# A change to a kernel

A Trainium2 kernel in raw Bass. Each change is traced through the code before it is run; then its result is given, and at the end why.

## The inputs

From the reference program:

~~~python
D_MODEL = 1024
BATCH = 1
SEQ = 256
DEPTH = 1
N_MEM = 256
MEM_HEADS = 4
MEM_HEAD_DIM = 128
MEM_WIDTH = MEM_HEADS * MEM_HEAD_DIM
GDN_HEADS = 4
GDN_HEAD_DIM = 128
GDN_WIDTH = GDN_HEADS * GDN_HEAD_DIM
GDN_CONV = 4
GDN_CHUNK = 64
CONV_WIDTH = 512
SHORT_CONV = 3
N_BRANCH = 3
N_EXPERTS = 32
TOP_K = 4
D_FF_EXPERT = 1024
SWIGLU_LIMIT = 7.0
SWIGLU_ALPHA = 1.702
MOE_BLOCK = 256
LN_EPS = 1e-5
RMS_EPS = 1e-6
DEEPNORM_ALPHA = (2 * DEPTH) ** 0.25
DEEPNORM_BETA = (8 * DEPTH) ** -0.25
IN_SPLIT_SIZES = (3 * GDN_WIDTH, GDN_HEADS, GDN_HEADS, GDN_WIDTH,
                  CONV_WIDTH, CONV_WIDTH, CONV_WIDTH, MEM_WIDTH, N_BRANCH * D_MODEL)
D_IN_PROJ = 3 * GDN_WIDTH + 2 * GDN_HEADS + GDN_WIDTH + 3 * CONV_WIDTH + MEM_WIDTH + N_BRANCH * D_MODEL
kernel_name = 'hybrid_gdn_shortconv_memxattn_moe_deepnorm'
_drawn_inputs = setup_inputs
def setup_inputs(seed: int = 0) -> dict:
    key = jax.random.key(seed)
    ks = jax.random.split(key, 24)
    f32 = jnp.float32
    L = DEPTH
    def nrm(k, shape, scale):
        return jax.random.normal(k, shape, f32) * scale
    dt = jnp.exp(jax.random.uniform(ks[7], (L, GDN_HEADS), f32, float(np.log(1e-3)), float(np.log(1e-1))))
    return {
        'x': nrm(ks[0], (BATCH, SEQ, D_MODEL), 1.0),
        'mem': nrm(ks[1], (BATCH, N_MEM, D_MODEL), 1.0),
        'ln0_g': 1.0 + nrm(ks[2], (D_MODEL,), 0.02),
        'ln0_b': nrm(ks[3], (D_MODEL,), 0.02),
        'w_in': nrm(ks[4], (L, D_MODEL, D_IN_PROJ), D_MODEL ** -0.5),
        'conv_qkv': nrm(ks[5], (L, GDN_CONV, 3 * GDN_WIDTH), GDN_CONV ** -0.5),
        'conv_mix': nrm(ks[6], (L, SHORT_CONV, CONV_WIDTH), SHORT_CONV ** -0.5),
        'a_log': jnp.log(jax.random.uniform(ks[8], (L, GDN_HEADS), f32, 1.0, 16.0)),
        'dt_bias': dt + jnp.log(-jnp.expm1(-dt)),
        'gdn_norm': 1.0 + nrm(ks[9], (L, GDN_HEAD_DIM), 0.02),
        'w_mem_kv': nrm(ks[10], (L, D_MODEL, 2 * MEM_WIDTH), D_MODEL ** -0.5),
        'w_br': nrm(ks[11], (L, N_BRANCH, GDN_WIDTH, D_MODEL), GDN_WIDTH ** -0.5),
        'w_o': nrm(ks[12], (L, D_MODEL, D_MODEL), DEEPNORM_BETA * D_MODEL ** -0.5),
        'ln1_g': 1.0 + nrm(ks[13], (L, D_MODEL), 0.02),
        'ln1_b': nrm(ks[14], (L, D_MODEL), 0.02),
        'w_router': nrm(ks[15], (L, D_MODEL, N_EXPERTS), D_MODEL ** -0.5),
        'b_router': nrm(ks[16], (L, N_EXPERTS), 0.01),
        'w_gate_up': nrm(ks[17], (L, N_EXPERTS, D_MODEL, 2 * D_FF_EXPERT), D_MODEL ** -0.5),
        'b_gate_up': nrm(ks[18], (L, N_EXPERTS, 2 * D_FF_EXPERT), 0.01),
        'w_down': nrm(ks[19], (L, N_EXPERTS, D_FF_EXPERT, D_MODEL), DEEPNORM_BETA * D_FF_EXPERT ** -0.5),
        'b_down': nrm(ks[20], (L, N_EXPERTS, D_MODEL), 0.01),
        'ln2_g': 1.0 + nrm(ks[21], (L, D_MODEL), 0.02),
        'ln2_b': nrm(ks[22], (L, D_MODEL), 0.02),
    }
def setup_inputs(seed=0):
    import zlib
    import numpy as np
    out = dict(_drawn_inputs(seed))
    spreads = {}
    factors = {'gdn_norm': 4.293,
     'b_router': 2.933,
     'b_gate_up': 8.0,
     'b_down': 8.0,
     'ln2_g': 2.751,
     'ln2_b': 2.828}
    for name, (base, spread) in spreads.items():
        noise = np.random.default_rng([zlib.crc32(name.encode()), seed]).standard_normal(out[name].shape)
        drawn = base * np.exp(spread * noise) if base else spread * noise
        out[name] = __import__('jax').numpy.asarray(drawn.astype(out[name].dtype))
    for name, factor in factors.items():
        out[name] = (out[name] * factor).astype(out[name].dtype)
    return out
~~~

## The kernel

This version passes the check below. Parts that the changes do not touch are left out, as marked.

~~~python
from contextlib import ExitStack
import concourse.bass as bass
from concourse import mybir
F32 = mybir.dt.float32
F32R = mybir.dt.float32r
I32 = mybir.dt.int32
U32 = mybir.dt.uint32
BF16 = mybir.dt.bfloat16
ALU = mybir.AluOpType
ACT = mybir.ActivationFunctionType
AX = mybir.AxisListType
P = 128
D = 1024
T = 256
NT = T // P
KD = D // P
H = 4
DH = 128
W = H * DH
NMEM = 256
CHUNK = 64
NPB = NT * H
# ... lines 23 to 29 left out
SLOT = 4096
RAW = 3
PIECE = SLOT // 4
SPLITS = 3
# ... lines 34 to 40 left out
RMS_EPS = 1e-6
ALPHA = 2 ** 0.25
LIMIT = 7.0
SWIGLU_ALPHA = 1.702
NOT_HERE = 1000.0
BIG = 1e30
C_QKV, C_AB = 0, 3 * W
C_Z = C_AB + 2 * H
C_XC, C_GB, C_GC, C_QM = C_Z + W, C_Z + 2 * W, C_Z + 3 * W, C_Z + 4 * W
C_GL = C_Z + 5 * W
# ... lines 51 to 63 stand in the diff
    + ["olen", "onorm"]
)
def mixer_schedule():
    order = [("memT", 0), ("prep", 0), ("memT", 1), ("prep", 1), ("memT", 2), ("memT", 3)]
    order += [("ln stats", t) for t in range(NT)] + [("prep", 2), ("prep", 3)] + [("ln root", t) for t in range(NT)]
# ... lines 69 to 87 stand in the diff
        order += [attention.pop(0)]
        order += [("g", s) for s in g[:2 if len(g) > KD - n else 1]]
        g = g[2 if len(g) > KD - n else 1:]
    assert not g and not attention
    for b in (2, 1, 0):
        order += [("gate", b, n) for n in range(KD)] if b < 2 else []
        for n in range(KD):
            order += [("br", b, n)]
            if b == 0:
                order += [("sum hi", n)] + ([("sum", n - 1)] if n else [])
            if b == 2:
                order += {0: [("g", "olen")], 3: [("g", "onorm")]}.get(n, [])
        order += [("sum", KD - 1)] if b == 0 else []
        order += [("ya", 0)] if b == 2 else []
    order += [("wo", 0, t) for t in range(NT)]
    order += [("wo", 1, 0), ("ln", 1, 0), ("wo", 1, 1), ("ln", 1, 1), ("x1T", 0, 0), ("x1T", 0, 1)]
    order += [("x1T", 1, 0), ("x1T", 1, 1), ("logits", 0), ("logits", 1)]
    order += [("rank", 0)]
# ... lines 106 to 108 left out
    for s in order:
# ... lines 110 to 127 left out
def hybrid_layer(nc, x, mem, ln0_g, ln0_b, w_in, conv_qkv, conv_mix, a_log, dt_bias, gdn_norm,
                 w_mem_kv, w_br, w_o, ln1_g, ln1_b, w_router, b_router, w_gate_up, b_gate_up,
                 w_down, b_down, ln2_g, ln2_b, out):
    with ExitStack() as ctx:
        def sb(name, shape, dt=F32, scope=ctx):
            return scope.enter_context(nc.sbuf_tensor(name, shape, dt))
        def sem(name):
            return ctx.enter_context(nc.semaphore(name))
# ... lines 136 to 138 left out
        ROW_B, N_ROWS = ROW_G + KD, ROW_G + 2 * KD
        ps = [ctx.enter_context(nc.psum_tensor(f"bank{n}", [P, 512], F32)) for n in range(8)]
        class Space:
            def __init__(self, tensor, size):
                self.tensor, self.size, self.used = tensor, size, 0
            def at(self, start, *shape):
# ... lines 145 to 152 left out
            def new(self, *shape):
                a, n = self.at(self.used, *shape), 1
                for k in shape:
                    n *= k
                self.used += n
                return a
        hx = sb("hx", [P, NT, D])
        raw01 = sb("raw", [P, 2, SLOT])
        ident = sb("ident", [P, P])
        ones = sb("ones", [P, P])
        before = sb("before", [P, P])
# ... lines 164 to 167 left out
        tiny = Space(sb("tiny", [P, 172]), 172)
        ln_stats = [[tiny.new(6) for _ in range(2)] for _ in range(NT)]
        ln_mv, ln_std, ln_rstd = tiny.new(NT, 2), tiny.new(NT), tiny.new(NT)
        eps_ln, eps_rms = tiny.new(1), tiny.new(1)
        pre_g, beta = tiny.new(NT, H), tiny.new(NT, H)
        gb_o = tiny.used
        t_a, t_b, t_c = tiny.new(NT, H), tiny.new(NT, H), tiny.new(NT, H)
        gb_cols = tiny.at(gb_o, 2, KD)
# ... lines 176 to 186 stand in the diff
        raw = [raw01[:, 0, :], raw01[:, 1, :], e.new(SLOT)]
        R = 1024
        o_pad = e.used; e.new(3 * R)
        squares = e.at(o_pad, 2 * H, T)
        T1, LTs = e.at(o_pad, NPB, CHUNK), [e.at(o_pad + R, NPB, CHUNK), e.at(o_pad + 2 * R, NPB, CHUNK)]
        nq, o_tok = e.at(o_pad, H, 2 * T), e.at(o_pad + 2 * R, NT, W)
        o_qkv = e.used; qkvT = e.new(12, T)
        qT, kT, vT = qkvT[:, 0:H, :], qkvT[:, H:2 * H, :], qkvT[:, 2 * H:3 * H, :]
        u_tok = e.at(o_qkv + R, NT, W)
        kbe, vbeta = e.at(o_qkv + R, NPB, P), e.at(o_qkv + 2 * R, NPB, P)
        o_eb = e.used; expg = e.new(NPB, P)
        state, vnew = e.at(o_eb, H, DH), e.at(o_eb + W, H, DH)
        LT = e.new(NPB, P)
        blocks = e.at(e.used, LEVELS + 1, P)
        kend = e.new(NPB, P)
        zs, qm, kmT = e.new(H, T), e.new(H, T), e.new(H, NMEM)
        assert e.used >= 4 * SLOT
        vm = e.new(NT, W)
        decayT_o = e.used; decayT = e.new(NPB, P)
        yaT = e.at(decayT_o, H, T)
        o_gb = e.used; gb, xc = e.new(H, T), e.new(H, T)
        first_gates = e.at(o_gb, KD, T)
# ... lines 209 to 224 left out
        block_upper, block_ones, negmask = (sb(n, [P, P], scope=early) for n in ("block_upper", "block_ones", "negmask"))
# ... lines 226 to 280 left out
        h_turned, h_split = sem("h_turned"), sem("h_split")
# ... lines 282 to 290 left out
        bank_free = [sem(f"bank_free{n}") for n in range(BANKS)]
        bank_hi = sem("bank_hi")
        x1_added = sem("x1_added")
        consts, pads = sem("consts"), sem("pads")
        cols_turned, cols_ready = sem("cols_turned"), sem("cols_ready")
        pool_chain, dve_chain, act_chain = sem("pool_chain"), sem("dve_chain"), sem("act_chain")
        ln_var, ln_root, ln_done = sem("ln_var"), sem("ln_root"), sem("ln_done")
# ... lines 298 to 304 stand in the diff
        ya_ready, ya_hi, ya_split = sem("ya_ready"), sem("ya_hi"), sem("ya_split")
        sum_ready, sum_hi = sem("sum_ready"), sem("sum_hi")
        r_max, r_exp, r_mask, r_sel, r_cols, r_items, r_turned = (sem(n) for n in (
            "r_max", "r_exp", "r_mask", "r_sel", "r_cols", "r_items", "r_turned"))
        moe_consts = sem("moe_consts")
        onehots, gathered, tokens_in = sem("onehots"), sem("gathered"), sem("tokens_in")
        rows_copied, x_turned, tokens_cut = sem("rows_copied"), sem("x_turned"), sem("tokens_cut")
# ... lines 312 to 342 left out
        def piece_views(q):
            n, j = q // 4, q % 4
            kind = MIXER_SLOTS[n][0]
            flat, hi, lo = raw[n % RAW], w_hi[:, q % SPLITS, :], w_lo[:, q % SPLITS, :]
            if kind == "br":
                k, src = H, flat.rearrange("p (k n) -> p k n", k=H)[:, :, 2 * P * j:2 * P * (j + 1)]
            elif kind in ("kv", "wo"):
                k, src = 2, flat.rearrange("p (k n) -> p k n", k=KD)[:, 2 * j:2 * j + 2, :]
            else:
                k, src = KD, flat.rearrange("p (k n) -> p k n", k=KD)[:, :, P * j:P * (j + 1)]
            return src, hi.rearrange("p (k n) -> p k n", k=k), lo.rearrange("p (k n) -> p k n", k=k)
        def as_f32(a):
            return a.bitcast(F32)
        GP, GD, GA = {}, {}, {}
        gp = gd = ga = 0
# ... lines 358 to 366 stand in the diff
        CHUNK_ROWS = [slice(CHUNK * n, CHUNK * (n + 1)) for n in range(P // CHUNK)]
        def act_gdn(act, name):
            a = nc.scalar
            if name == "decay":
                act.wait_ge(g_dve, GD["decay"])
                for n in range(2):
                    a.activation(expg[:, H * n:H * n + H, :].rearrange("p a b -> p (a b)"), ps[4 + n][:, :], ACT.Exp)
                a.activation(bexp, gcum, ACT.Exp).then_inc(g_act, 1)
                a.activation(kend_s, kend_s, ACT.Exp).then_inc(g_act, 1)
# ... lines 376 to 386 stand in the diff
                for p in range(NPB):
                    ins = a.activation(kend[:, p, :], ps[4 + p // 4][:, (p % 4) * P:(p % 4 + 1) * P], ACT.Copy,
                                       scale=kend_s[:, p // H, p % H:p % H + 1])
                ins.then_inc(g_act, 1)
            elif name.startswith("lx") and name != "lx0":
                act.wait_ge(g_pe, GP[name])
                a.copy(T1.rearrange("p a b -> p (a b)"), ps[4][:, :]).then_inc(g_act, 1)
            elif name == "kcum":
                act.wait_ge(g_pe, GP[name])
                for s, rows in enumerate(CHUNK_ROWS):
                    a.mul(nq_tiles[:, :, :, 3 * CHUNK * s:3 * CHUNK * s + CHUNK],
                          ps[4 + s][:, :].rearrange("p (t h n) -> p t h n", t=NT, h=H), -1.0)
                a.copy(nq_tiles[:, :, :, CHUNK:3 * CHUNK], qT.rearrange("p h (t n) -> p t h n", t=NT)).then_inc(g_act, 1)
            elif name.startswith("state"):
                c = int(name[5:])
                rows = CHUNK_ROWS[1 - c % 2]
                act.wait_ge(g_pe, GP[name])
# ... lines 404 to 410 stand in the diff
            mm, tr = nc.tensor.matmul, nc.tensor.transpose
            def out4(n):
                return ps[4 + n // 4][:, (n % 4) * P:(n % 4 + 1) * P]
            def spread(a, t, n):
                return a[:, t, n:n + 1].broadcast_to([P, P])
            def out_c(b, rows, p):
# ... lines 417 to 449 stand in the diff
                for p in range(NPB):
                    for rows in CHUNK_ROWS:
                        ins = mm(out_c(6, rows, p), chunk_T(kT, p)[:, rows], chunk_T(qT, p)[:, rows], start=True, stop=True)
            elif name == "tokens":
                pe.wait_ge(g_dve, GD["scores"])
                for p in range(NPB):
                    tr(out4(p), chunk_T(kT, p), ident[:])
                for p in range(NPB):
                    ins = tr(out4(NPB + p), chunk_T(vT, p), ident[:])
            elif name.startswith("lx"):
                n = int(name[2:])
                pe.wait_ge(g_pool, n + 1)
                pe.wait_ge(g_dve, GD["tokens"] if n == 0 else GD["lx0"] if n == 1 else GD[f"xlx{n - 1}"])
                pe.wait_ge(g_act, GA["tokens"])
                for p in range(NPB):
                    for rows in CHUNK_ROWS:
                        ins = mm(out_c(4, rows, p), LTs[n % 2][rows, p, :], ident[rows, rows] if n == 0 else X[rows, p, :],
                                 start=True, stop=True)
            elif name.startswith("xlx"):
                n = int(name[3:])
                pe.wait_ge(g_act, GA[f"lx{n}"])
                for p in range(NPB):
                    for rows in CHUNK_ROWS:
                        ins = mm(out_c(4, rows, p), T1[rows, p, :], XT[rows, p, :], start=True, stop=True)
                if n < LEVELS - 1:
                    for p in range(NPB):
                        for rows in CHUNK_ROWS:
                            ins = mm(out_c(6, rows, p), XT[rows, p, :], T1[rows, p, :], start=True, stop=True)
            elif name == "kcum":
                pe.wait_ge(g_dve, GD[f"xlx{LEVELS - 1}"])
                for p in range(NPB):
                    for s, rows in enumerate(CHUNK_ROWS):
                        mm(out_c(4 + s, slice(0, P), p), kbe[rows, p, :], XT[rows, p, :], start=True, stop=True)
                for p in range(NPB):
# ... lines 484 to 486 left out
            elif name == "vnew0":
                return
            elif name.startswith("vnew"):
                c = int(name[4:])
                pe.wait_ge(g_act, GA[f"state{c - 1}"])
                pe.wait_ge(g_dve, GD[f"state{c - 1}"])
                for h in range(H):
                    ins = mm(ps[6][:, h * DH:(h + 1) * DH], nq[:, h, c * P:(c + 1) * P], state[:, h, :],
                             start=(h == 0), stop=False, skip_group_check=True)
            elif name.startswith("state"):
                c = int(name[5:])
                t, rows, others = c // 2, CHUNK_ROWS[c % 2], CHUNK_ROWS[1 - c % 2]
                pe.wait_ge(g_dve, GD[f"vnew{c}"])
                new = vnew if c else u_tok[:, 0, :].rearrange("p (h n) -> p h n", h=H)
                for h in range(H):
                    ins = mm(ps[6][others, h * DH:(h + 1) * DH], decayTc[rows, t * H + h, :], new[rows, h, :],
                             start=(c == 0 and h == 0), stop=True, skip_group_check=True)
                if c < T // CHUNK - 1:
                    for h in range(H):
                        ins = mm(ps[5][:, h * DH:(h + 1) * DH], kend[rows, t * H + h, :], new[rows, h, :], start=True, stop=True)
            elif name == "olen":
                return
            elif name == "olen":
                return
            elif name == "onorm":
                pe.wait_ge(g_dve, GD["olen"])
                for t in range(NT):
                    for h in range(H):
                        n = h * NT + t
                        ins = tr(out4(n), o_tok[:, t, h * DH:(h + 1) * DH], ident[:])
            ins.then_inc(g_pe, 1)
        def dve_gdn(v, name, step):
            d = nc.vector
# ... lines 520 to 556 stand in the diff
                for rows in CHUNK_ROWS:
                    step(d.tensor_tensor(LTc[rows], LTc[rows], decayT[rows, :, rows], ALU.mult))
                for rows in CHUNK_ROWS:
                    d.tensor_tensor(decayTc[rows], decayT[rows, :, rows], ps[6][rows, :].rearrange("p (a n) -> p a n", a=NPB), ALU.mult)
                qv = qT.rearrange("p h (t n) -> p t h n", t=NT)
                ev = expg.rearrange("p (t h) n -> p t h n", t=NT)
                for t in range(NT):
                    ins = d.tensor_tensor(qv[:, t, :, :], qv[:, t, :, :], ev[:, t, :, :], ALU.mult)
                ins.then_inc(g_dve, 1)
            elif name == "tokens":
                v.wait_ge(g_pe, GP[name])
# ... lines 568 to 570 left out
                for t in range(NT):
                    scaled(vbeta, 6 + t, t, beta)
                v.wait_ge(g_act, GA[name])
                for t in range(NT):
                    ins = scaled(kbe, 4 + t, t, bexp)
                ins.then_inc(g_dve, 1)
            elif name == "lx0":
                v.wait_ge(g_pool, 1)
                d.tensor_tensor(XT, ident_8, LTs[0], ALU.subtract)
                v.wait_ge(g_pe, GP[name])
                d.tensor_tensor(X, ident_8, ps[4][:, :].rearrange("p (a n) -> p a n", a=NPB), ALU.subtract).then_inc(g_dve, 1)
            elif name.startswith("xlx"):
                v.wait_ge(g_pe, GP[name])
# ... lines 584 to 587 left out
                ins.then_inc(g_dve, 1)
            elif name == "kcum":
                v.wait_ge(g_pe, GP[name])
                for t in range(NT):
                    ins = d.tensor_copy(u_tok[:, t, :], ps[6 + t][:, :])
                ins.then_inc(g_dve, 1)
            elif name in ("vnew0", "state3"):
                return
            elif name.startswith("vnew"):
                c = int(name[4:])
                rows = CHUNK_ROWS[c % 2]
                v.wait_ge(g_pe, GP[name])
                d.tensor_tensor(flat(vnew)[rows, :], u_tok[rows, c // 2, :], ps[6][rows, :], ALU.add).then_inc(g_dve, 1)
            elif name.startswith("state"):
                c = int(name[5:])
                v.wait_ge(g_pe, GP[name])
                for h in range(H):
                    o = ps[5][:, h * DH:(h + 1) * DH]
                    if c == 0:
                        ins = d.tensor_copy(state[:, h, :], o)
                    else:
                        ins = d.scalar_tensor_tensor(out=state[:, h, :], in0=state[:, h, :],
                                                     scalar=chunk_decay[:, (c // 2) * H + h, c % 2:c % 2 + 1],
                                                     in1=o, op0=ALU.mult, op1=ALU.add)
                ins.then_inc(g_dve, 1)
                v.wait_ge(g_dve, GD[name])
            elif name == "olen":
# ... lines 615 to 621 stand in the diff
                                ALU.mult).then_inc(g_dve, 1)
            elif name == "onorm":
                v.wait_ge(g_pe, GP[name])
                for n in range(2):
                    for s in range(2):
                        def half(a, s):
                            return a.rearrange("p (m s n) -> p m s n", s=2, n=CHUNK)[:, :, s, :]
                        cols = slice(512 * n, 512 * n + 512)
                        ins = d.scalar_tensor_tensor(out=half(flat(yaT)[:, cols], s), in0=half(ps[4 + n][:, :], 1 - s),
                                                     scalar=small_cols[:, ROW_NORM:ROW_NORM + 1], in1=half(flat(zs)[:, cols], s),
                                                     op0=ALU.mult, op1=ALU.mult)
                ins.then_inc(ya_ready, 1)
        def wait_copied(eng, kind, count):
            units = [u for u in UNITS if u[0] == kind][:count]
            for b in range(BANKS):
                turns = [turn_of(u) for u in units if bank_of(u) == b]
                if turns:
                    eng.wait_ge(bank_free[b], max(turns))
        def wait_sums(eng, count):
            for c in range(max(0, count - BANKS), count):
                eng.wait_ge(bank_free[bank_of(("br", 0, c))], turn_of(("br", 0, c)))
        def prep_lo(eng, ops, q, who):
            if lo_engine(q) == who:
                src, hi, lo = piece_views(q)
                eng.wait_ge(split_hi, q + 1)
                ops.tensor_tensor(lo, src, as_f32(hi), ALU.subtract).then_inc(split_lo[who], 1)
        def slot_dma(sp, n, j=0):
            kind, c = MIXER_SLOTS[n]
            dst = raw[n % RAW]
            if kind == "br":
                dst, src = dst.rearrange("p (k n) -> p k n", k=H), w_br[0, c].rearrange("(k p) n -> p k n", p=P)
            else:
                m = {"kv": w_mem_kv, "in": w_in, "wo": w_o}[kind][0]
                dst = dst.rearrange("p (k n) -> p k n", k=KD)
                src = m.rearrange("(k p) n -> p k n", p=P)[:, :, c:c + W]
            if n >= RAW:
                raw_spent(sp, n - RAW)
            if kind == "kv":
                sp.dma_start(dst[:, 2 * j:2 * j + 2, :], src[:, 2 * j:2 * j + 2, :]).then_inc(piece_in[4 * n + j], 16)
            else:
                sp.dma_start(dst, src).then_inc(raw_in[n % RAW], 16)
# ... lines 663 to 667 left out
        def chunk_dma(sp, c, gu, dn, dst, landed):
            if c < 4:
                src = gu[4 * P * (c // 2):4 * P * (c // 2 + 1), :].rearrange("(p k) n -> p (k n)", k=4)
                src = src[:, SLOT * (c % 2):SLOT * (c % 2 + 1)]
            else:
                src = dn[4 * P * (c - 4):4 * P * (c - 3), :].rearrange("(p k) n -> p (k n)", k=4)
            sp.dma_start(dst, src).then_inc(landed, 16)
# ... lines 675 to 683 left out
        def chunk_spent(eng, m, items=0):
            i, c = items + m // EC, m % EC
            if c == 3:
                eng.wait_ge(gu_done, i + 1)
            elif c == 5:
                eng.wait_ge(down_done, i + 1)
            else:
                eng.wait_ge(chunks_used, 4 * i + (c + 1 if c < 3 else 4))
# ... lines 692 to 695 left out
        def _(sp):
            def bcast(dst, src, done):
                sp.dma_start(dst, src).then_inc(done, 16)
# ... lines 699 to 784 left out
        def _(pool):
            chain = [0]
            def step(ins):
                chain[0] += 1
                ins.then_inc(pool_chain, 1)
                pool.wait_ge(pool_chain, chain[0])
            eng = nc.gpsimd
# ... lines 792 to 795 left out
            eng.memset(eps_rms, RMS_EPS).then_inc(consts, 1)
            eng.memset(upad[:, :, 0:2], 0.0).then_inc(pads, 1)
# ... lines 798 to 809 left out
            def decay_masks():
# ... lines 811 to 814 left out
                eng.tensor_scalar(negmask[:], block_upper[:], -1.0, BIG, ALU.add, ALU.mult).then_inc(consts, 1)
            def level_mask_of(n):
                step(eng.tensor_tensor(level_mask[:, n, :], blocks[:, n + 1, :], blocks[:, n, :], ALU.subtract))
                step(eng.affine_select(out=level_mask[:, n, :], in_=level_mask[:, n, :], pattern=[[1, P]],
                                       compare_op=ALU.is_gt, fill=0.0, base=0, channel_multiplier=-1))
            def chunk_masks():
                for rows in CHUNK_ROWS:
                    step(eng.tensor_copy(chunk_ident[rows, :], ident[rows, rows]))
                    step(eng.tensor_copy(chunk_mask[rows, :, :], level_mask[rows, :, rows]))
# ... lines 824 to 826 left out
            MASK_LEVEL = {("g", "tokens"): 0}
            MASK_LEVEL.update({("g", f"lx{n - 1}"): n for n in range(1, LEVELS)})
            for s in SCHEDULE:
                if s[0] == "prep":
                    prep_lo(pool, eng, s[1], "pool")
                    if s[1] == 1:
                        block_masks(range(4, LEVELS + 1))
                    if s[1] == 3:
                        decay_masks()
                    if s[1] in LEVEL_AFTER:
# ... lines 837 to 842 stand in the diff
                        pool.wait_ge(g_dve, GD["scores"])
                    if n >= 2:
                        pool.wait_ge(g_pe, GP[f"lx{n - 2}"])
                    if n == 2:
                        pool.wait_ge(g_dve, GD["lx0"])
                    m = chunk_mask[:, n:n + 1, :].broadcast_to([P, NPB, CHUNK])
                    eng.tensor_tensor(LTs[n % 2], LTc, m, ALU.mult).then_inc(g_pool, 1)
            wait_sums(pool, KD)
            eng.iota(slot_iota.rearrange("p (a b) -> p a b", b=CAP), pattern=[[0, 2], [1, CAP]], base=-int(NOT_HERE),
                     channel_multiplier=0, allow_small_or_imprecise_dtypes=True)
            step(eng.iota(part_iota, pattern=[[0, P]], base=0, channel_multiplier=1,
                          allow_small_or_imprecise_dtypes=True))
            for r in range(1, 4):
                step(eng.tensor_scalar(part_iota[NE * r:NE * (r + 1), :], part_iota[NE * r:NE * (r + 1), :], float(-NE * r),
                                       None, ALU.add))
            eng.iota(e_iota, pattern=[[1, NE]], base=0, channel_multiplier=0,
                     allow_small_or_imprecise_dtypes=True)
            eng.memset(ranks, NOT_HERE)
            eng.memset(weights, 0.0)
            eng.memset(ids, 0.0).then_inc(moe_consts, 1)
        @block.scalar
        def _(act):
            chain = [0]
            a = nc.scalar
            def step(ins):
                chain[0] += 1
                ins.then_inc(act_chain, 1)
                act.wait_ge(act_chain, chain[0])
            def ln_root_of(n, t):
                act.wait_ge(ln_var, NT * n + t + 1)
                a.activation(ln_std[:, t:t + 1], ln_mv[:, t, 1:2], ACT.Sqrt, bias=eps_ln[:, 0:1]).then_inc(ln_root, 1)
            def bank(u, n=T):
                return ps[bank_of(u)][:, 0:n]
            def silu(n):
                act.wait_ge(bank_free[bank_of(("qkv", n))], turn_of(("qkv", n)))
                a.activation(qkvT[:, n, :], qkvT[:, n, :], ACT.Silu).then_inc(silu_done, 1)
            act.wait_ge(consts, 2)
            a.activation(ln_std[:, 0:1], eps_ln, ACT.Sqrt)
            for s in SCHEDULE:
# ... lines 882 to 885 left out
                if kind == "prep":
# ... lines 887 to 895 left out
                    src, hi, _ = piece_views(q)
                    a.copy(hi, src).then_inc(split_hi, 1)
# ... lines 898 to 917 left out
                elif kind == "qkv":
# ... lines 919 to 921 left out
                    a.activation(qkvT[:, s[1], :], bank(s), ACT.Copy,
                                 scale=small_cols[:, 36 + s[1]:37 + s[1]]).then_inc(first_tap, 1)
# ... lines 924 to 927 left out
                elif kind == "decay functions":
                    act.wait_ge(bank_free[bank_of(("abT", 0))], turn_of(("abT", 0)))
# ... lines 930 to 936 left out
                    a.activation(t_b, t_b, ACT.Ln, bias=1.0).then_inc(ab_act, 1)
                elif kind == "z":
                    a.activation(zs[:, s[1], :], bank(s), ACT.Silu).then_inc(free, 1)
                elif kind == "xc":
                    a.copy(xc[:, s[1], :], bank(s)).then_inc(free, 1)
                elif kind == "gb":
                    a.copy(gb[:, s[1], :], bank(s)).then_inc(free, 1)
                elif kind == "qm":
                    a.copy(qm[:, s[1], :], bank(s)).then_inc(free, 1)
                    if s[1] == 0:
                        act.wait_ge(yb_ready, 1)
                        wait_copied(act, "vm", 2)
                        a.copy(src_hi[:, H:2 * H, :], xc).then_inc(yb_hi, 1)
                elif kind == "score":
                    act.wait_ge(att_max, s[1] + 1)
                    for t in range(NT):
                        ins = a.activation(probs[:, s[1], t, :], ps[bank_of(s)][:, t * T:(t + 1) * T], ACT.Exp,
                                           bias=s_neg[:, s[1], t:t + 1], scale=DH ** -0.5,
# ... lines 955 to 979 left out
                elif kind == "x1T":
                    t, j = s[1:]
                    if j == 0:
                        for k in range(4):
                            ins = a.activation(x1T[:, k, t * P:(t + 1) * P], ps[bank_of(s)][:, k * P:(k + 1) * P],
                                               ACT.Identity, scale=small_cols[:, ROW_G + k:ROW_G + k + 1],
                                               bias=small_cols[:, ROW_B + k:ROW_B + k + 1])
                        ins.then_inc(free, 1)
                elif kind == "logits" and s[1] == 1:
                    for t in range(NT):
                        act.wait_ge(r_max, t + 1)
                        a.activation(el[:, t, :], logits[:, t, :], ACT.Exp, bias=r_neg[:, t:t + 1])
                        a.activation(top_e[:, t, 0:TOPK], top_v[:, t, 0:TOPK], ACT.Exp,
                                     bias=r_neg[:, t:t + 1], accum_out=r_sum[:, t:t + 1]).then_inc(r_exp, 1)
# ... lines 994 to 998 left out
            def item(i):
                copy_rows(i + 1)
                act.wait_ge(gate_cut, i + 1)
                a.activation(sig1, gate1, ACT.Sigmoid, scale=SWIGLU_ALPHA).then_inc(sig_done, 1)
# ... lines 1003 to 1017 left out
        def _(pe):
            mm = nc.tensor.matmul
            tr = nc.tensor.transpose
            def piece(q):
                pe.wait_ge(split_lo[lo_engine(q)], lo_count(q))
                _, hi, lo = piece_views(q)
# ... lines 1024 to 1028 left out
            def project(s, rhs_hi, rhs_lo, c=0, nk=KD):
                hi, lo = piece(PIECES_OF[s][-1])
                for k in range(nk):
                    if s == ("qkv", 0) and k % 4 == 0:
                        pe.wait_ge(h_split, 3 + k // 4)
# ... lines 1034 to 1056 left out
            def project_rows(s, lhs_hi, lhs_lo, sums=False, apart=False):
                both = [s, s[:-1] + (1,)]
                order = [(j, t) for j in range(4) for t in range(NT)]
                if sums:
                    order = [(j, t) for t in range(NT) for j in (0, 1)] + order[4:]
                if apart:
                    order = order[:4] + [(j, t) for t in range(NT) for j in (2, 3)]
# ... lines 1064 to 1090 left out
            for s in SCHEDULE:
# ... lines 1092 to 1094 left out
                if kind == "cols":
                    pe.wait_ge(rows_in, 80)
                    tr(ps[3][:, 0:N_ROWS], small_rows[:, :], ident[0:N_ROWS, 0:N_ROWS]).then_inc(cols_turned, 1)
# ... lines 1098 to 1130 left out
                elif kind == "abT":
                    pe.wait_ge(bank_free[bank_of(("ab", 0))], turn_of(("ab", 0)))
# ... lines 1133 to 1137 left out
                elif kind == "score":
                    wait_copied(pe, "qm", s[1] + 1)
# ... lines 1140 to 1196 left out
            def bias():
# ... lines 1198 to 1331 left out
        def _(v):
            d = nc.vector
            chain = [0]
            def step(ins):
                chain[0] += 1
                ins.then_inc(dve_chain, 1)
                v.wait_ge(dve_chain, chain[0])
            def half_stats(t, c):
                return d.bn_stats(ln_stats[t][c], hx[:, t, 512 * c:512 * c + 512])
            def variance(t):
                d.bn_aggr(ln_mv[:, t, :], tiny.at(12 * t, 12)).then_inc(ln_var, 1)
# ... lines 1343 to 1369 left out
            for s in SCHEDULE:
# ... lines 1371 to 1403 left out
                if kind == "log decay":
# ... lines 1405 to 1407 left out
                    d.tensor_tensor(g_log, t_c, ea.rearrange("p (a h) -> p a h", a=1).broadcast_to([P, NT, H]),
                                    ALU.mult).then_inc(g_dve_scal, 1)
# ... lines 1410 to 1432 left out
                if kind == "hT":
# ... lines 1434 to 1437 left out
                    d.tensor_tensor(lo, ps[4 + 2 * t + j][:, :].rearrange("p (a b) -> p a b", b=P), as_f32(hi),
                                    ALU.subtract).then_inc(h_split, 1)
# ... lines 1440 to 1444 left out
                if kind in ("memT", "ym"):
                    hi_parts += 1
                    v.wait_ge(bank_hi, hi_parts)
                    if kind == "memT":
                        hi, lo = (p[:, 2 * s[1]:2 * s[1] + 2, :] for p in (src_hi, src_lo))
                        src = bk[:, :].rearrange("p (a b) -> p a b", a=2)
                    else:
                        hi, lo = (p[:, s[1], :] for p in (src_hi, src_lo))
                        src = bk[:, 0:T]
                    d.tensor_tensor(lo, src, as_f32(hi), ALU.subtract).then_inc(free, 1)
                elif kind == "qkv":
                    c = s[1]
                    o = qkvT[:, c, :]
                    v.wait_ge(first_tap, c + 1)
                    for back in range(1, 4):
                        tap = 12 * (3 - back) + c
                        ins = d.scalar_tensor_tensor(out=o[:, back:T], in0=bk[:, 0:T - back], scalar=small_cols[:, tap:tap + 1],
                                                     in1=o[:, back:T], op0=ALU.mult, op1=ALU.add)
# ... lines 1463 to 1471 stand in the diff
                elif kind == "abT":
                    full()
                    v.wait_ge(adt_in, 32)
                    ab = bk[:, 0:NT * 2 * H].rearrange("p (t n) -> p t n", t=NT)
                    for t in range(NT):
                        step(d.tensor_tensor(pre_g[:, t, :], ab[:, t, 0:H], adt[:, 1, :], ALU.add))
                    d.tensor_copy(beta, ab[:, :, H:2 * H]).then_inc(free, 1)
                elif kind == "gc":
                    full()
                    if s[1] == 0:
                        wait_copied(v, "xc", 4)
                        v.wait_ge(pads, 1)
                    d.tensor_tensor(upad[:, s[1], 2:2 + T], bk[:, 0:T], xc[:, s[1], :], ALU.mult).then_inc(free, 1)
                elif kind == "gb":
                    c = s[1]
                    if c == 0:
                        wait_copied(v, "gc", 4)
                    o = xc[:, c, :]
                    step(d.tensor_scalar(o, upad[:, c, 0:T], small_cols[:, ROW_MIX + c:ROW_MIX + c + 1], None, ALU.mult))
                    for j in range(1, 3):
                        step(d.scalar_tensor_tensor(out=o, in0=upad[:, c, j:j + T], scalar=small_cols[:, ROW_MIX + 4 * j + c:ROW_MIX + 4 * j + c + 1],
                                                    in1=o, op0=ALU.mult, op1=ALU.add))
# ... lines 1494 to 1497 left out
                elif kind == "qm" and s[1] == 1:
                    v.wait_ge(yb_hi, 1)
                    d.tensor_tensor(src_lo[:, H:2 * H, :], xc, as_f32(src_hi[:, H:2 * H, :]), ALU.subtract).then_inc(yb_split, 1)
                elif kind == "score":
# ... lines 1502 to 1504 left out
                    d.tensor_scalar(s_neg[:, h, :], s_max[:, h, :], -DH ** -0.5, None, ALU.mult).then_inc(att_max, 1)
                elif kind == "br":
# ... lines 1507 to 1512 left out
                    else:
# ... lines 1514 to 1516 left out
                        if b == 1:
                            d.tensor_tensor(m, bk[:, 0:T], m, ALU.add).then_inc(free, 1)
                        else:
                            d.tensor_tensor(bk[:, 0:T], bk[:, 0:T], m, ALU.add).then_inc(sum_ready, 1)
                elif kind == "wo":
# ... lines 1522 to 1524 left out
                    d.scalar_tensor_tensor(out=o, in0=o, scalar=ALPHA, in1=bk[:, :], op0=ALU.mult, op1=ALU.add).then_inc(free, 1)
# ... lines 1526 to 1537 left out
                elif kind == "logits":
# ... lines 1539 to 1543 left out
                    d.tensor_tensor(logits[:, t, :], bk[:, 0:NE], br_bc[:], ALU.add).then_inc(free, 1)
# ... lines 1545 to 1575 left out
            def copy_tokens(i):
# ... lines 1577 to 1581 left out
                d.tensor_tensor(slots, slots, over_slots(1), ALU.add).then_inc(tokens_in, 1)
            def hidden(i):
# ... lines 1584 to 1591 left out
                d.scalar_tensor_tensor(out=h_tok, in0=ps[2][:, :], scalar=1.0, in1=gate1, op0=ALU.add, op1=ALU.mult).then_inc(hid_done, 1)
# ... lines 1593 to 1622 left out
            def further_items():
# ... lines 1624 to 1634 left out
                d.tensor_scalar(count_i[0:1, :], ps[3][0:1, 1:2], float(NE), None, ALU.add).then_inc(r_sel, 1)
# ... lines 1636 to 1650 left out
            for t in range(NT):
# ... lines 1652 to 1655 left out
                d.bn_aggr(ln_mv[:, t, :], tiny.at(12 * t, 12)).then_inc(ln_var, 1)
            for t in range(NT):
# ... lines 1658 to 1660 left out
                for c in range(2):
# ... lines 1662 to 1664 left out
                    d.scalar_tensor_tensor(out=o, in0=o, scalar=ln_rstd[:, t:t + 1],
                                           in1=lnp2[:, 1, 512 * c:512 * c + 512], op0=ALU.mult, op1=ALU.add).then_inc(half_out, 1)
# ... lines 1667 to 1688 left out
~~~

## The check

Each version is built for the chip and then run in the instruction-level simulator with its race detector on. The run must end, and the outputs must be finite and agree with the reference within bounds. A version can fail by a data race, a semaphore race, a deadlock, NaN or inf, wrong values, a read of memory that it has not written, or a refusal by the build. The simulator fills memory that was never written with NaN and refuses most reads of bytes that still belong to an earlier tile.

## Change 1, to the kernel above

~~~diff
--- before.py
+++ after.py
@@ -51,13 +51,13 @@
 MIXER_SLOTS = (
     [("kv", 0), ("kv", W)]
     + [("in", C_QKV + W * n) for n in range(3)]
-    + [("in", c) for c in (C_Z, C_XC, C_GC, C_GB, C_QM)]
+    + [("in", c) for c in (C_XC, C_GC, C_GB, C_QM, C_Z)]
     + [s for b in (2, 1, 0) for s in (("in", C_GL + D * b), ("in", C_GL + D * b + W), ("br", b))]
     + [("wo", 0), ("wo", W)]
 )
 N_MIX = len(MIXER_SLOTS)
 GDN_STEPS = (
-    ["scalars", "decay", "norms", "lengths", "scores", "tokens"]
+    ["norms", "scalars", "decay", "scores", "tokens"]
     + ["lx0"] + [f"{half}{n}" for n in range(1, LEVELS) for half in ("lx", "xlx")]
     + ["kcum"]
     + [f"{half}{n}" for n in range(T // CHUNK) for half in ("vnew", "state")]
@@ -69,19 +69,19 @@
     order += [("km", 0), ("ln", 0, 0), ("prep", 4), ("prep", 5), ("ln", 0, 1), ("prep", 6), ("km copy",), ("prep", 7), ("prep", 8)]
     order += [("hT", t, j) for t in range(NT) for j in range(2)] + [("prep", 9), ("vm", 0), ("prep", 10), ("vm", 1), ("cols",)]
     order += [("ab split",)]
-    order += [("qkv", 0), ("qkv", 1), ("ab", 0), ("qkv", 2), ("abT", 0), ("qkv", 3), ("decay functions",)]
-    order += [("qkv", 4), ("qkv", 5), ("log decay",), ("qkv", 6), ("qkv", 7)] + [("g", "scalars"), ("qkv", 8), ("qkv", 9), ("g", "decay")]
-    order += [("qkv", 10), ("qkv", 11)]
-    g = [s for s in GDN_STEPS if s not in ("scalars", "decay", "olen", "onorm")]
-    long = [(kind, n) for kind in ("z", "xc", "gc", "gb", "qm") for n in range(4)]
-    order += [long.pop(0) for _ in range(2)]
+    order += [("qkv", 0), ("qkv", 1), ("ab", 0), ("qkv", 2), ("abT", 0)] + [("qkv", n) for n in range(3, 12)]
+    order += [("decay functions",), ("g", "norms")]
+    g = [s for s in GDN_STEPS if s not in ("norms", "scalars", "decay", "olen", "onorm")]
+    long = [(kind, n) for kind in ("xc", "gc", "gb", "qm", "z") for n in range(4)]
+    at = {("xc", 1): [("log decay",)], ("xc", 2): [("g", "scalars")], ("xc", 3): [("g", "decay")]}
     for unit in long:
-        order += [unit]
-        if unit not in (("xc", 0), ("xc", 2)):
+        order += [unit] + at.get(unit, [])
+        if unit[0] != "xc" and unit != ("gc", 0):
             order += [("g", g.pop(0))]
         if unit[0] == "qm":
             order += [("score", unit[1])] + ([("soft", unit[1] - 1)] if unit[1] else [])
-    order += [("soft", H - 1)]
+        if unit == ("z", 0):
+            order += [("soft", H - 1)]
     attention = [("pT", 0), ("pT", 1), ("ym", 0), ("pT", 2), ("ym", 1), ("pT", 3), ("ym", 2), ("ym", 3)]
     for n in range(KD):
         order += [("gate", 2, n)]
@@ -176,11 +176,12 @@
         ids_o = tiny.used
         g_log, ea = tiny.new(NT, H), tiny.new(H)
         gcum, bexp, kend_s = tiny.new(NT, H), tiny.new(NT, H), tiny.new(NT, H)
+        beta_k = t_a
         chunk_decay = tiny.new(NPB, 2)
         ids, cnt, ext, ext2 = tiny.at(ids_o, ITEMS), *(tiny.at(ids_o + ITEMS + n, 1) for n in range(3))
         assert ids_o + ITEMS + 3 <= tiny.used
         o_ss, o_rs = tiny.new(NPB), tiny.new(NPB)
-        inv_norm = tiny.new(NT, 2 * H)
+        o_eps, log_k = tiny.new(NT, H), tiny.new(NT, H)
         early = ExitStack()
         EARLY = 21900 + SLOT
         e = Space(sb("early", [P, EARLY], scope=early), EARLY)
@@ -298,7 +299,7 @@
         silu_done = sem("silu_done")
         g_pe, g_dve, g_act, g_pool = sem("g_pe"), sem("g_dve"), sem("g_act"), sem("g_pool")
         ab_split, ab_act = sem("ab_split"), sem("ab_act")
-        g_dve_scal, g_dve_sq = sem("g_dve_scal"), sem("g_dve_sq")
+        g_dve_scal, squared = sem("g_dve_scal"), sem("squared")
         att_max, att_p = sem("att_max"), sem("att_p")
         gated = sem("gated")
         yb_ready, yb_hi, yb_split = sem("yb_ready"), sem("yb_hi"), sem("yb_split")
@@ -358,9 +359,9 @@
         for name in GDN_STEPS:
             gp += name not in ("vnew0", "olen")
             GP[name] = gp
-            ga += {"lx0": 0, "decay": 3, "norms": 1, "tokens": 1, "kcum": 1, "olen": 1}.get(name, 1 if name.startswith(("lx", "state")) else 0)
+            ga += {"lx0": 0, "decay": 3, "norms": 2, "tokens": 1, "kcum": 1, "olen": 1}.get(name, 1 if name.startswith(("lx", "state")) else 0)
             GA[name] = ga
-            gd += {"lx0": 1, "scalars": 1, "decay": 1, "norms": 1, "lengths": 1, "scores": 1, "tokens": 1, "olen": 2, "kcum": 1, "vnew0": 0, "state3": 0}.get(
+            gd += {"lx0": 1, "scalars": 1, "decay": 1, "norms": 1, "scores": 1, "tokens": 1, "olen": 2, "kcum": 1, "vnew0": 0, "state3": 0}.get(
                 name, 1 if name.startswith(("xlx", "vnew", "state")) else 0)
             GD[name] = gd
         nq_tiles = nq.rearrange("p h (t n) -> p t h n", t=NT)
@@ -376,11 +377,10 @@
                 a.activation(decayT, decayT, ACT.Exp).then_inc(g_act, 1)
             elif name == "norms":
                 act.wait_ge(g_pe, GP["norms"])
-                for t in range(NT):
-                    for n in range(2):
-                        ins = a.activation(inv_norm[:, t, 4 * n:4 * n + 4], ps[4 + 2 * t + n][:, 0::P], ACT.Sqrt,
-                                           bias=eps_rms[:, 0:1])
-                ins.then_inc(g_act, 1)
+                a.activation(log_k, ps[4][:, NPB:2 * NPB].rearrange("p (t h) -> p t h", t=NT), ACT.Ln,
+                             bias=eps_rms[:, 0:1]).then_inc(g_act, 1)
+                act.wait_ge(g_act, GA["norms"] - 1)
+                a.activation(beta_k, log_k, ACT.Exp, scale=-0.5).then_inc(g_act, 1)
             elif name == "tokens":
                 act.wait_ge(g_pe, GP["tokens"])
                 act.wait_ge(g_act, GA["decay"])
@@ -404,7 +404,7 @@
                 a.copy(o_tok[rows, c // 2, :], ps[6][rows, :]).then_inc(g_act, 1)
             elif name == "olen":
                 act.wait_ge(g_dve, GD["state3"] + 1)
-                a.activation(o_rs, o_ss, ACT.Sqrt, bias=eps_rms[:, 0:1], scale=1.0 / DH).then_inc(g_act, 1)
+                a.activation(o_rs, o_ss, ACT.Sqrt).then_inc(g_act, 1)
         def pt4(h):
             return pT[:, 2 * (h % 2):2 * (h % 2) + 2, :]
         def pe_gdn(pe, name):
@@ -417,33 +417,27 @@
                 return ps[b][rows, p * CHUNK:(p + 1) * CHUNK]
             def chunk_T(a, p):
                 return a[:, p % H, (p // H) * P:(p // H + 1) * P]
-            if name == "scalars":
+            if name == "norms":
+                pe.wait_ge(squared, 2 * H)
+                pe.wait_ge(h_split, 2 * NT)
+                for n in range(2 * H):
+                    for t in range(NT):
+                        at = NPB * (n // H) + t * H + n % H
+                        ins = mm(ps[4][:, at:at + 1], squares[:, n, t * P:(t + 1) * P], ones[:, 0:1], start=True, stop=True)
+            elif name == "scalars":
                 pe.wait_ge(g_dve_scal, 1)
                 pe.wait_ge(consts, 3)
                 mm(ps[3][:, 0:NPB], block_upper[:], g_log, start=True, stop=True)
                 ins = mm(ps[3][:, NPB:2 * NPB], block_ones[:], g_log, start=True, stop=True)
             elif name == "decay":
                 pe.wait_ge(g_dve, GD["scalars"])
-                pe.wait_ge(h_split, 2 * NT)
                 for p in range(NPB):
                     mm(out4(p), spread(g_log, p // H, p % H), block_upper[:], start=True, stop=True)
                 for p in range(NPB):
-                    ins = mm(out4(NPB + p), spread(beta, p // H, p % H), ident[:], start=True, stop=True)
-            elif name == "norms":
-                pe.wait_ge(g_dve_sq, 1)
+                    ins = mm(out4(NPB + p), spread(beta_k, p // H, p % H), ident[:], start=True, stop=True)
+            elif name == "scores":
                 pe.wait_ge(g_dve, GD["decay"])
-                pe.wait_ge(g_act, GA["decay"])
-                for t in range(NT):
-                    for n in range(2 * H):
-                        ins = mm(out4(t * 2 * H + n), squares[:, n, t * P:(t + 1) * P], ones[:], start=True, stop=True)
-            elif name == "lengths":
-                pe.wait_ge(g_dve, GD["norms"])
-                for n in range(2 * H):
-                    for t in range(NT):
-                        ins = mm(ps[4 + n // 2][:, (n % 2) * T + t * P:(n % 2) * T + (t + 1) * P],
-                                 spread(inv_norm, t, n), ident[:], start=True, stop=True)
-            elif name == "scores":
-                pe.wait_ge(g_dve, GD["lengths"])
+                pe.wait_ge(g_act, GA["decay"] - 2)
                 for p in range(NPB):
                     for rows in CHUNK_ROWS:
                         mm(out_c(4, rows, p), chunk_T(kT, p)[:, rows], chunk_T(kT, p)[:, rows], start=True, stop=True)
@@ -520,37 +514,31 @@
             def flat(a):
                 return a.rearrange("p a b -> p (a b)")
             ident_8 = chunk_ident[:].rearrange("p (a n) -> p a n", a=1).broadcast_to([P, NPB, CHUNK])
-            if name == "scalars":
+            if name == "norms":
+                v.wait_ge(g_pe, GP[name])
+                d.tensor_scalar(o_eps, ps[4][:, 0:NPB].rearrange("p (t h) -> p t h", t=NT), RMS_EPS, RMS_EPS * DH,
+                                ALU.add, ALU.mult).then_inc(g_dve, 1)
+            elif name == "scalars":
+                v.wait_ge(g_act, GA["norms"])
+                step(d.tensor_tensor(beta_k, beta_k, beta, ALU.mult))
                 v.wait_ge(g_pe, GP[name])
                 step(d.tensor_copy(gcum, ps[3][:, 0:NPB].rearrange("p (t h) -> p t h", t=NT)))
-                d.tensor_tensor(kend_s, ps[3][:, NPB:2 * NPB].rearrange("p (t h) -> p t h", t=NT), gcum,
+                step(d.scalar_tensor_tensor(out=log_k, in0=log_k, scalar=0.5, in1=gcum, op0=ALU.mult, op1=ALU.add))
+                d.tensor_tensor(kend_s, ps[3][:, NPB:2 * NPB].rearrange("p (t h) -> p t h", t=NT), log_k,
                                 ALU.subtract).then_inc(g_dve, 1)
             elif name == "decay":
                 v.wait_ge(g_pe, GP[name])
                 for p in range(NPB):
                     d.scalar_tensor_tensor(out=decayT[:, p, :], in0=ps[4 + p // 4][:, (p % 4) * P:(p % 4 + 1) * P],
-                                           scalar=gcum[:, p // H, p % H:p % H + 1], in1=negmask[:],
+                                           scalar=log_k[:, p // H, p % H:p % H + 1], in1=negmask[:],
                                            op0=ALU.subtract, op1=ALU.add)
                 for n in range(2):
                     ins = d.tensor_copy(flat(LT[:, H * n:H * n + H, :]), ps[6 + n][:, :])
                 ins.then_inc(g_dve, 1)
-            elif name == "norms":
+            elif name == "scores":
                 v.wait_ge(g_act, GA["decay"])
-                step(d.tensor_tensor(bexp, bexp, beta, ALU.mult))
+                step(d.tensor_tensor(bexp, bexp, beta_k, ALU.mult))
                 step(d.tensor_copy(chunk_decay, expg[:, :, CHUNK - 1::CHUNK]))
-                v.wait_ge(g_act, GA[name])
-                d.reciprocal(inv_norm, inv_norm).then_inc(g_dve, 1)
-            elif name == "lengths":
-                v.wait_ge(g_pe, GP[name])
-                for n in range(2):
-                    o = flat(kT)[:, 512 * n:512 * n + 512]
-                    d.tensor_tensor(o, o, ps[6 + n][:, :], ALU.mult)
-                for n in range(2):
-                    o = flat(qT)[:, 512 * n:512 * n + 512]
-                    ins = d.scalar_tensor_tensor(out=o, in0=o, scalar=DH ** -0.5, in1=ps[4 + n][:, :],
-                                                 op0=ALU.mult, op1=ALU.mult)
-                ins.then_inc(g_dve, 1)
-            elif name == "scores":
                 v.wait_ge(g_pe, GP[name])
                 for rows in CHUNK_ROWS:
                     step(d.tensor_tensor(LTc[rows], LT[rows, :, rows], ps[4][rows, :].rearrange("p (a n) -> p a n", a=NPB), ALU.mult))
@@ -615,7 +603,9 @@
                 v.wait_ge(g_act, GA["state3"])
                 of = o_tok.rearrange("p t (h n) -> p (t h) n", h=H)
                 step(d.tensor_tensor(LT, of, of, ALU.mult))
-                d.tensor_reduce(o_ss, LT, AX.X, ALU.add).then_inc(g_dve, 1)
+                step(d.tensor_reduce(o_ss, LT, AX.X, ALU.add))
+                d.scalar_tensor_tensor(out=o_ss, in0=o_ss, scalar=1.0 / DH, in1=o_eps.rearrange("p t h -> p (t h)"),
+                                       op0=ALU.mult, op1=ALU.add).then_inc(g_dve, 1)
                 v.wait_ge(g_act, GA[name])
                 step(d.reciprocal(o_rs, o_rs))
                 d.tensor_tensor(of, of, o_rs.rearrange("p (a b) -> p a b", b=1).broadcast_to([P, NPB, P]),
@@ -837,6 +827,18 @@
                         level_mask_of(LEVEL_AFTER[s[1]])
                     if s[1] == 22:
                         chunk_masks()
+                if s[0] == "qkv" and 1 <= s[1] <= 2 * H:
+                    c = s[1] - 1
+                    pool.wait_ge(silu_done, c + 1)
+                    if c < H:
+                        def halves(a):
+                            return a.rearrange("p (t s n) -> p t s n", t=NT, s=2)
+                        for k in range(2):
+                            src = halves(qkvT[:, c, :])[:, :, 1 - k, :]
+                            ins = eng.tensor_tensor(halves(squares[:, c, :])[:, :, k, :], src, src, ALU.mult)
+                    else:
+                        ins = eng.tensor_tensor(squares[:, c, :], qkvT[:, c, :], qkvT[:, c, :], ALU.mult)
+                    ins.then_inc(squared, 1)
                 if s in MASK_LEVEL:
                     n = MASK_LEVEL[s]
                     if n == 0:
@@ -1463,9 +1465,6 @@
                         if back < 3:
                             step(ins)
                     ins.then_inc(free, 1)
-                    if c == 11:
-                        v.wait_ge(silu_done, 12)
-                        d.tensor_tensor(squares, qkvT[:, 0:2 * H, :], qkvT[:, 0:2 * H, :], ALU.mult).then_inc(g_dve_sq, 1)
                 elif kind == "ab":
                     full()
                     d.tensor_copy(ab_rows[0:2 * H, :], bk[0:2 * H, 0:T]).then_inc(free, 1)
~~~

### Trace

1. Hunks in order.
- `MIXER_SLOTS`: the z weight slot moves behind qm.
- `GDN_STEPS`: "lengths" is dropped, "norms" comes first.
- Schedule: "norms" follows qkv 11; "log decay", "scalars", "decay" follow xc 1, 2, 3; z units come last; ("soft", 3) follows ("z", 0).
- `tiny`: `inv_norm` (16 floats) becomes `o_eps`, `log_k` (8 each); `beta_k` aliases `t_a`.
- `g_dve_sq` becomes `squared`.
- GA "norms" is 2; GD loses "lengths".
- ACT "norms": Ln and Exp from `ps[4]`; "olen": plain Sqrt.
- PE: "norms" writes 16 single columns of `ps[4]`; "decay" uses `beta_k` and loses its `h_split` wait; "scores" gets new waits.
- DVE: `o_eps`, `beta_k`, `log_k`, `kend_s`, `bexp`; q and k are no longer normalised; "olen" adds `o_eps`.
- Pool writes `squares`; DVE's squaring and its `silu_done` wait of 12 go.

2. Counters. GP: norms 1, scalars 2, decay 3, scores 4, tokens 5. GA: norms 2, scalars 2, decay 5, scores 5, tokens 6. GD: norms 1, scalars 2, decay 3, scores 4, tokens 5. ACT increments `g_act` twice in "norms" and three times in "decay"; DVE increments `g_dve` once in each of norms, scalars, decay, scores. The tables match the code. The `tiny` total stays at 16 floats for this place.

3. Schedule length. The old list had `g` with two more entries (norms, lengths) and popped on 18 − 2 = 16 units. The new loop pops on 20 − 4 − 1 = 15 units from a list two shorter, so one entry fewer is left for the gate loop. With 64-row chunks and LEVELS taken as 6 (its definition is left out): scores, tokens, lx0, ten lx/xlx, kcum, eight vnew/state make 22; 7 remain. Trip n = 0: 7 > 8 is false, one popped; n = 6 pops the last; n = 7 slices an empty list. `assert not g` holds.

4. PE "norms". `at = NPB * (n // H) + t * H + n % H`: n = 0 gives 0 and 4; n = 3 gives 3 and 7; n = 4 gives 8 and 12; n = 7 gives 11 and 15. All 16 columns are written once, each with `start=True`, which clears bits but keeps data, and nothing accumulates. `squares` is written by Pool for c = 0..7 (qkv 1..8), each after `pool.wait_ge(silu_done, c + 1)`, eight increments against `pe.wait_ge(squared, 2 * H)`. For c < H two instructions write disjoint halves and only the second increments; the Trainium skill (TensorE: Matmul & The Clock Gate) calls the queue FIFO per core, and each core owns the same partitions in both, so the second completion covers the first. The earlier readers of `ps[4..7]` (hT) are closed by `pe.wait_ge(h_split, 2 * NT)`, which also precedes "decay" on the PE queue.

5. Who reads `ps[4]` after PE "norms"? ACT:
`act.wait_ge(g_pe, GP["norms"])` then `a.activation(log_k, ps[4][:, NPB:2 * NPB]..., ACT.Ln, ...)`.
DVE:
`v.wait_ge(g_pe, GP[name])` then `d.tensor_scalar(o_eps, ps[4][:, 0:NPB]..., ...).then_inc(g_dve, 1)`.
Both wait for `g_pe >= 1`, the same increment. Columns 0..7 and 8..15 are bytes 0..63 of one bank, on all 128 partitions, so all four quadrants are shared. Is either read ordered behind the other? DVE "norms" has no wait on `g_act`; ACT "norms" has no wait on `g_dve`. Before this step, DVE's last unit is qkv 11 and ACT's is "decay functions"; neither lies behind the other engine's "norms". The link `v.wait_ge(g_act, GA["norms"])` stands in "scalars", after DVE's read. The Trainium skill (PSUM — Partial Sum Buffer) states that any two of the engines on one bank and quadrant collide, a ScalarE read with a VectorE read included, even at disjoint columns. The passing code keeps such pairs apart: in "decay" ACT waits `GD["decay"]` before reading `ps[4 + n]`, and in "tokens" DVE waits `GA[name]` before `scaled(kbe, 4 + t, ...)`. In the old "norms" ACT was the only reader. The new pair is an unordered ScalarE read and VectorE read of bank 4, released by one semaphore edge: a bank conflict.

6. PE "decay" overwrites `ps[4..7]` after `pe.wait_ge(g_dve, GD["scalars"])` = 2. DVE reaches that increment after its own read (increment 1) and after `g_act >= 2`, which follows ACT's Ln. The `beta_k` product is completed by `step` before increment 2. Both the overwrite and the read of `beta_k` are ordered.

7. `beta_k = t_a`. ACT writes it in "norms", right behind "decay functions". If that unit reads `t_a`, or "log decay", now scheduled after "norms", reads it, the Exp would overwrite a live value. Lines 930 to 936 and 1405 to 1407 are left out; the printed "log decay" line reads only `t_c` and `ea`. This stays open and carries no weight in the verdict.

8. PE "scores" overwrites `ps[4]` and `ps[6]`. `GA["decay"] - 2` = 3 is the increment on `a.activation(bexp, gcum, ACT.Exp)`, which follows the two `expg` reads of `ps[4]`, `ps[5]` in ACT's strict FIFO; those reads carry no increment of their own, so this rests on in-order completion on one engine. DVE's reads are covered by `g_dve >= 3`. DVE "scores" waits `g_act >= 5` before `bexp`, `expg`, `decayT`, and copies `chunk_decay` before use. The chain holds.

9. The removed `v.wait_ge(silu_done, 12)`. q and k are covered through `squared` = 8 at PE "norms". `vT` is transposed in "tokens" after `g_dve >= 4`, which follows `g_act >= 5`; the silu calls precede "norms" on ACT if silu(11) is issued there, and those call sites are left out. `squares` shares bytes with `T1` and `LTs[0]`; Pool rewrites `LTs[0]` only after `GD["scores"]`, far behind PE "norms".

10. Values. `log_k` = ln(|k|² + eps); `beta_k` = beta/|k|. After `0.5 * log_k + gcum`, `decayT` and `kend_s` carry 1/|k| of the partition's token through the Exp. `LTc` = beta_k(column) · k·k · decay/|k|(row), the normalised product. `kbe` = k · exp(gcum) · beta/|k|, and `vbeta` keeps `beta`. The output row grows by s = sqrt(|q|² + eps) · sqrt(DH), so eps must become eps · s², which is `(x + RMS_EPS) * RMS_EPS * DH`. `o_tok` takes `rows = CHUNK_ROWS[1 - c % 2]`, so tokens lie with halves swapped, and Pool's `1 - k` swap of q squares matches. The algebra is consistent and the Ln argument is positive.

11. Legality and waits. Pool's operands are all SBUF; each new DVE instruction has at most one PSUM input. No new wait points at a later unit in the printed lines: Pool needs silu(c), PE "norms" needs Pool's qkv 8 turn. z now ends well before "onorm" reads `zs`.

12. Weighing. The build should accept the change, counts agree, and the arithmetic holds. The fault on printed lines is step 5: ACT and DVE read PSUM bank 4 with nothing between them, on every schedule, at the first GDN step. The alias of step 7 would be met at about the same place but cannot be shown. The forecast is a race report on bank 4 at "norms"; a pass would need the detector to let two readers of disjoint columns through.

Verdict before the run: it fails with a data race (chance of passing: 33 in 100).

### Result

The version failed with a data race.

~~~text
PsumBankConflict: PSUM bank conflict (core 0): Activation READ(bank4) and the earlier DVE READ(bank4) both use PSUM bank 4, partitions 0-31, and nothing orders them: the earlier instruction is DVE instruction #75 and engine Activation is only synchronized with DVE instructions through #74.
Prior Instruction I-5802 : DVE TensorScalarPtr wait:S[g_pe]>=1 out=[dt.float32@tiny_set+142:[[172, 128], [1, 8]]] in=[dt.float32@bank4_set:[[512, 128], [1, 8]], 0.000001, 0.000128] op0=AluOpType.add reverse0=False op1=AluOpType.mult reverse1=False apply_transpose=False is_tensor_scalar_addr=False is_scalar_tensor_tensor=False is_tensor_tensor_scan=False negate_second_output=False  update:S[g_dve]++1
Current Instruction I-892 : ACT Activation wait:S[g_pe]>=1 out=[dt.float32@tiny_set+150:[[172, 128], [1, 8]]] in=[dt.float32@bank4_set+8:[[512, 128], [1, 8]], dt.float32@tiny_set+33:[[172, 128], [1, 1]], 1, 0] func=ActivationFunctionType.Ln  update:S[g_act]++1
~~~

## Trying a fix

Step 5 found this fault: ACT I-892 (`Ln`, bank 4 from column 8) and DVE I-5802 (#75, columns 0 to 7) both wait only `g_pe` >= 1. A repair can order one read behind the other; an ACT wait for `GD["norms"]`, the increment on I-5802, suffices.

~~~diff
--- before.py
+++ after.py
@@ -378,4 +378,5 @@
             elif name == "norms":
                 act.wait_ge(g_pe, GP["norms"])
+                act.wait_ge(g_dve, GD["norms"])
                 a.activation(log_k, ps[4][:, NPB:2 * NPB].rearrange("p (t h) -> p t h", t=NT), ACT.Ln,
                              bias=eps_rms[:, 0:1]).then_inc(g_act, 1)
~~~

`GD["norms"]` is 1 and I-5802 carries that increment, so ACT reads bank 4 only after the DVE read has completed. DVE "norms" waits only for PE, so no cycle arises, and no count changes. The other printed pairs on banks 4 to 7 are already ordered. The remaining risk is hidden: `beta_k` shares bytes with `t_a`, and the left-out part of "log decay" may still read them. A pass is the likelier outcome. Chance of passing: 77 in 100.

The patched version failed with a data race.

~~~text
PsumBankConflict: PSUM bank conflict (core 0): PE WRITE(bank5) and the earlier Activation READ(bank5) both use PSUM bank 5, partitions 0-31, and nothing orders them: the earlier instruction is Activation instruction #138 and engine PE is only synchronized with Activation instructions through #136. Two engines may not access one 2048-byte PSUM bank within the same 32-partition quadrant at the same time, reads included and whether or not their bytes overlap (here partitions 0-127 on Activation and 0-127 on PE): the bank is one single-ported RAM per partition and the hardware does not arbitrate. On trn2 the NEFF runs to completion and NRT reports TRAINIUM_NC_ERROR_TYPE_PSUM_COLLISION (NRT_EXEC_COMPLETED_WITH_ERR, code 1004), a colliding read can return corrupted data and a colliding Activation or DVE write is mostly dropped; measured for every pairing of a PE write, an Activation read or write and a DVE read or write in one block, clean across quadrants and across banks. Order the two with a semaphore wait, or put them on different banks. (neuron-cc's scheduler fences such pairs, in a p
~~~

### A second try, on top of the first

The first fault is gone; its message no longer appears, and another that it hid now shows. The message is cut, so the unit is inferred. PE writes bank 5 with Activation's read #138 unordered; PE has seen Activation only through #136. ACT "kcum" reads `ps[4 + s]`, bank 4 then bank 5, likely #137 and #138, after the `z` 2 unit. PE's next printed write there is "state0", `mm(ps[5][:, ...], kend[...], ...)`. It waits only `GD["vnew0"]`, equal to `GD["kcum"]`; DVE "kcum" waits only for PE. The old schedule likely ordered the pair through the attention units between; the change to `long` and the loop removed that. PE "state" must wait for ACT's "kcum" increment: `GA["vnew0"]` equals it, and for later chunks `GA[f"vnew{c}"]` is a count that "vnew" already awaits.

~~~diff
--- before.py
+++ after.py
@@ -493,4 +493,5 @@
                 t, rows, others = c // 2, CHUNK_ROWS[c % 2], CHUNK_ROWS[1 - c % 2]
                 pe.wait_ge(g_dve, GD[f"vnew{c}"])
+                pe.wait_ge(g_act, GA[f"vnew{c}"])
                 new = vnew if c else u_tok[:, 0, :].rearrange("p (h n) -> p h n", h=H)
                 for h in range(H):
~~~

ACT's last "kcum" instruction increments `g_act` after both bank reads, so "state0" then writes bank 5 behind them. ACT "kcum" waits only for PE "kcum", which is earlier, so no cycle arises; no counter table changes. Two risks remain: the cut message leaves the PE unit inferred, and the shorter distance between units may expose another incidental ordering in the tail, for instance around `zs` or the attention units. A pass is still more likely. Chance of passing: 72 in 100.

The patched version passed the check.

The run confirms that the two waits suffice, and the passing try cures the conflict in the simulator (not run on a chip). The unit, "state0", was inferred from a cut message, and the pass bears it out, since the new wait adds order only for c = 0. The wait also holds back the `ps[6]` matmuls and covers the `nq_tiles` copy, so that overlap is given up. "The other printed pairs on banks 4 to 7 are already ordered" was false: "kcum" and "state0" were not.

## Why change 1 failed

Two faults stood in the change, and one rule decides both. The Trainium skill, PSUM — Partial Sum Buffer, has any two of TensorE, ScalarE and VectorE collide on one bank and 32-partition quadrant at once, reads against reads included, at disjoint columns too.

In "norms" the passing kernel had ACT as the only reader, so no pair of readers existed; the change added DVE's read behind the same `g_pe` wait.

The second fault is a write against a read. The printed waits of "state0" bound DVE, never ACT's "kcum" reads. Before the change, with LEVELS taken as 6, score 3 and its softmax came after "kcum", and the units between them and "state0" likely waited, for a result or for a bank, on one of them; that edge was incidental and rests on left-out lines. The new order puts that softmax ahead of "kcum", so the edge no longer covers those reads.

On a chip both faults are real too: such accesses that overlap in time raise `PSUM_COLLISION`, and a colliding read can return wrong data.

The trace in hindsight. Step 5 decided the first fault and its reading holds. The trace did not look at PE "state0": its printed wait is on `g_dve` alone. Step 12 therefore counts one fault on the printed lines where there were two. The second run, with only the "norms" wait added, failed on bank 5, so the change carried both faults.

Step 3 rested on a guessed LEVELS of 6; steps 7, 9 and 11 rested on left-out lines. Step 7's doubt, the alias `beta_k = t_a`, is not touched by the repair and stands in the patched version, which passed, so it is no fault in the simulator; the same holds for the removed `v.wait_ge(silu_done, 12)` of step 9 and the increment-free `expg` reads of step 8. Step 12's doubt that the detector might let two readers of disjoint columns through is settled: it refuses them.

To carry over. When a change packs two matmul results into one PSUM bank and hands one to ScalarE and the other to VectorE, check that one read is ordered behind the other, directly or through a chain of waits, or that the results lie in different banks or quadrants; disjoint columns and read-only access do not separate them. When it also reorders the schedule, check that each bank's next writer is still ordered behind every earlier reader, by a wait of its own or by a chain of waits that the new order keeps; a chain through units that happened to stand between can vanish when they move.
